# A change to a kernel

A Trainium2 kernel in Tile. Each change is traced through the code before it is run; then its result is given, and at the end why.

## The inputs

From the reference program:

~~~python
D_MODEL = 1024
BATCH = 1
SEQ = 2048
DEPTH = 2
CHUNK = 64
HEAD_DIM = 64
D_MIX = D_MODEL
A_WIDTH = D_MIX // 4
R_WIDTH = 3 * D_MIX // 8
F_WIDTH = 3 * D_MIX // 8
A_GROUPS = A_WIDTH // HEAD_DIM
R_HEADS = R_WIDTH // HEAD_DIM
F_HEADS = F_WIDTH // HEAD_DIM
A_BLOCK = 128
Q_BLOCK = 128
ROPE_THETA = 10000.0
EPS = 1e-6
A_COLS = 3 * A_WIDTH
R_COLS = 4 * R_WIDTH
F_COLS = 4 * F_WIDTH + F_HEADS
D_IN = A_COLS + R_COLS + F_COLS
kernel_name = "hybrid_gmlp_retention_fox_block"
_drawn_inputs = setup_inputs
def setup_inputs(seed: int = 0) -> dict:
    key = jax.random.key(seed)
    ks = jax.random.split(key, 9)
    f32 = jnp.float32
    x = jax.random.normal(ks[0], (BATCH, SEQ, D_MODEL), f32)
    pre_gain = 1.0 + 0.02 * jax.random.normal(ks[1], (DEPTH, D_MODEL), f32)
    post_gain = 1.0 + 0.02 * jax.random.normal(ks[2], (DEPTH, D_MODEL), f32)
    w_in = jax.random.normal(ks[3], (DEPTH, D_MODEL, D_IN), f32) * (D_MODEL ** -0.5)
    b_forget = 3.0 + 0.5 * jax.random.normal(ks[4], (DEPTH, F_HEADS), f32)
    a_norm_gain = 1.0 + 0.02 * jax.random.normal(ks[5], (DEPTH, A_GROUPS, HEAD_DIM), f32)
    a_spatial_w = jax.random.normal(ks[6], (DEPTH, A_GROUPS, A_BLOCK, A_BLOCK), f32) * (A_BLOCK ** -0.5)
    a_spatial_b = 1.0 + 0.02 * jax.random.normal(ks[7], (DEPTH, A_GROUPS, A_BLOCK), f32)
    w_out = jax.random.normal(ks[8], (DEPTH, D_MIX, D_MODEL), f32) * (D_MIX ** -0.5)
    return {"x": x, "pre_gain": pre_gain, "post_gain": post_gain, "w_in": w_in,
            "b_forget": b_forget, "a_norm_gain": a_norm_gain, "a_spatial_w": a_spatial_w,
            "a_spatial_b": a_spatial_b, "w_out": w_out}
def setup_inputs(seed=0):
    import zlib
    import numpy as np
    out = dict(_drawn_inputs(seed))
    spreads = {}
    factors = {}
    for name, (base, spread) in spreads.items():
        noise = np.random.default_rng([zlib.crc32(name.encode()), seed]).standard_normal(out[name].shape)
        drawn = base * np.exp(spread * noise) if base else spread * noise
        out[name] = __import__('jax').numpy.asarray(drawn.astype(out[name].dtype))
    for name, factor in factors.items():
        out[name] = (out[name] * factor).astype(out[name].dtype)
    return out
~~~

## The kernel

This version passes the check below.

~~~python
from contextlib import ExitStack
import numpy as np
import concourse.bass as bass
import concourse.tile as tile
from concourse import mybir
from concourse._compat import with_exitstack
from concourse.masks import make_identity
F32 = mybir.dt.float32
F32R = mybir.dt.float32r
AF = mybir.ActivationFunctionType
ALU = mybir.AluOpType
AX = mybir.AxisListType
PSUM = bass.MemoryType.PSUM
DRAM = bass.MemoryType.DRAM
P = 128
SEQ = 2048
DM = 1024
NT = SEQ // P
KT = DM // P
HD = 64
NSB = 4
EPS = 1e-6
BIG = 1e30
NU = 27
LEAD = 20
PRE = 14
TLEAD = 3
POOL_EVERY = 4
NS = 2
class Background:
    def __init__(self):
        self.active = []
    def add(self, gen):
        try:
            next(gen)
            self.active.append(gen)
        except StopIteration:
            pass
    def tick(self):
        for gen in list(self.active):
            try:
                next(gen)
            except StopIteration:
                self.active.remove(gen)
    def drain(self):
        while self.active:
            self.tick()
def wait(n):
    for _ in range(n):
        yield
@with_exitstack
def trunk(ctx, tc, a, out):
    nc = tc.nc
    mm = nc.tensor.matmul
    depth = a["w_in"].shape[0]
    const = ctx.enter_context(tc.tile_pool(name="const", bufs=1))
    dram = ctx.enter_context(tc.tile_pool(name="dram", bufs=1, space=DRAM))
    ps = ctx.enter_context(tc.tile_pool(name="ps", bufs=1, space=PSUM))
    big = ctx.enter_context(tc.tile_pool(name="big", bufs=4))
    tp = ctx.enter_context(tc.tile_pool(name="tp", bufs=2))
    up = ctx.enter_context(tc.tile_pool(name="up", bufs=NU))
    ctx.enter_context(tc.manual_schedule())
    bg = Background()
    def U(name, dt=F32):
        return up.tile([P, 1024], dt, name=name, tag="u")
    BANKS = {"S": (512, NS), "B": (512, 6 - NS), "D": (512, 2)}
    def bank(name, tag):
        n, bufs = BANKS[tag]
        return ps.tile([P, n], F32, name=name, tag=tag, bufs=bufs)
    def big_tile(name, dt=F32):
        return big.tile([P, KT, 512], dt, name=name, tag="big")
    def small(name, shape, bufs=4):
        return tp.tile(shape, F32, name=name, tag=name, bufs=bufs)
    def heads(ap):
        return ap.rearrange("p (h d) -> p h d", d=HD)
    ident = const.tile([P, P], F32, name="ident")
    make_identity(nc, ident)
    mhalf = const.tile([P, 2], F32, name="mhalf")
    nc.vector.memset(mhalf, -0.5)
    def load_const(name, shape, src):
        t = const.tile(shape, F32, name=name)
        nc.sync.dma_start(out=t, in_=src)
        return t
    def bcast(src, n, tag):
        t = const.tile([P, n], F32, name=tag, tag=tag)
        nc.sync.dma_start(out=t, in_=src.partition_broadcast(P))
        return t
    def load_gain(src):
        t = U("gain")
        nc.sync.dma_start(out=t, in_=src.partition_broadcast(P))
        return t
    def load_x(src):
        x = U("x")
        nc.sync.dma_start(out=x, in_=src)
        return x
    def rstd_of(pieces, junk):
        ss = small("ss", [P, 2])
        rs = small("rs", [P, 1])
        for i, (ap, c) in enumerate(pieces):
            nc.scalar.activation(out=junk[:, c], in_=ap, func=AF.Square, accum_out=ss[:, i:i + 1])
        sm = ss[:, 0:1]
        if len(pieces) == 2:
            nc.gpsimd.tensor_tensor(out=rs, in0=ss[:, 0:1], in1=ss[:, 1:2], op=ALU.add)
            sm = rs
        nc.gpsimd.tensor_scalar(out=rs, in0=sm, scalar1=1.0 / DM, scalar2=EPS, op0=ALU.mult, op1=ALU.add)
        nc.gpsimd.tensor_tensor(out=rs, in0=rs, in1=mhalf[:, 0:1], op=ALU.pow)
        return rs
    def norm(x, gain, hT, t, lag, tag):
        h = U("h")
        rs = rstd_of([(x, slice(0, DM))], h)
        nc.vector.scalar_tensor_tensor(out=h, in0=x, scalar=rs, in1=gain, op0=ALU.mult, op1=ALU.mult)
        yield from wait(lag)
        for g in range(2):
            pt = bank("pt", tag)
            for k in range(4):
                kk = 4 * g + k
                nc.tensor.transpose(pt[:, k * P:(k + 1) * P], h[:, kk * P:(kk + 1) * P], ident)
            nc.scalar.copy(out=hT[t // 4][:, 4 * g:4 * g + 4, (t % 4) * P:(t % 4 + 1) * P],
                           in_=pt.rearrange("p (k c) -> p k c", c=P))
            if g == 0:
                yield
    def split(src, on_pool=False):
        t = U("HL", F32R)
        n = 1
        for d in src.shape[1:]:
            n *= d
        H, L = t[:, 0:n], t[:, 512:512 + n]
        v = (lambda ap: ap) if len(src.shape) == 2 else (lambda ap: ap.rearrange("p (k c) -> p k c", c=src.shape[2]))
        nc.scalar.copy(out=v(H), in_=src)
        eng = nc.gpsimd if on_pool else nc.vector
        eng.tensor_tensor(out=v(L), in0=src, in1=v(H), op=ALU.subtract)
        return H, L
    def weight_gen(pieces, dst, pool=lambda k: True):
        pend = []
        for k in range(KT + 2):
            if k < KT:
                if k % 2 == 0:
                    f2 = U("wf")
                f = f2[:, (k % 2) * 512:(k % 2 + 1) * 512]
                off = 0
                for src, w in pieces:
                    ap = src[k]
                    o_ = f[:, off:off + w]
                    if len(ap.shape) == 3:
                        o_ = o_.rearrange("p (c e) -> p c e", c=ap.shape[1])
                    nc.sync.dma_start(out=o_, in_=ap)
                    off += w
                pend.append(f[:, :off])
            if k > 1:
                dst.append(split(pend[k - 2], on_pool=pool(k)))
            yield
    def in_proj(l, hT, w0, next_norm):
        w_in = a["w_in"][l].rearrange("(k p) e -> k p e", p=P)
        rz = w_in[:, :, 768:2304].rearrange("k p (c e) -> k p c e", c=4)
        az = w_in[:, :, 0:768].rearrange("k p (c e) -> k p c e", c=3)
        chunks = [("v", [(w_in[:, :, 3072:3456], 384), (w_in[:, :, 3840:3846], 6)]),
                  ("g", [(w_in[:, :, 3456:3840], 384)]),
                  ("q", [(w_in[:, :, 2304:2688], 384)]), ("k", [(w_in[:, :, 2688:3072], 384)])]
        chunks += [(("a", m), [(az[:, :, :, m * P:(m + 1) * P], 384)]) for m in range(2)]
        chunks += [(("r", m), [(rz[:, :, :, m * P:(m + 1) * P], 512)]) for m in range(3)]
        W = [w0] + [[] for _ in chunks[1:]]
        qk = [[dram.tile([2, 2, HD, SEQ], F32, name=f"qk{l}{w}{m}") for m in range(3)] for w in range(2)]
        vscr = dram.tile([SEQ, 6, P], F32, name=f"vscr{l}")
        cscr = dram.tile([6, SEQ], F32, name=f"cscr{l}")
        gscr = [dram.tile([512, 384], F32, name=f"gscr{l}{s}") for s in range(NSB)]
        y = [dram.tile([512, DM], F32, name=f"y{l}{s}") for s in range(NSB)]
        lg = const.tile([P, 6, NT], F32, name="lg", tag="lg")
        bf = bcast(a["b_forget"][l], 6, "bf")
        qbds = tp.tile([P, 2, 2, P], F32, name="qbds", tag="qbds", bufs=1)
        nc.gpsimd.memset(qbds, 0.0)
        def qk_post(which, m, b, z):
            zt = U("zHL", F32R)
            zH, zL = zt[:, 0:512], zt[:, 512:1024]
            if which == 0:
                nc.scalar.activation(out=zH, in_=z, func=AF.Copy, scale=-0.125)
                nc.vector.scalar_tensor_tensor(out=zL, in0=z, scalar=-0.125, in1=zH, op0=ALU.mult, op1=ALU.subtract)
            else:
                nc.scalar.copy(out=zH, in_=z)
                nc.vector.tensor_tensor(out=zL, in0=z, in1=zH, op=ALU.subtract)
            for e in range(2):
                for i, zz in enumerate((zH, zL)):
                    nc.sync.dma_start(out=qk[which][m][e, i, :, b * 512:(b + 1) * 512],
                                      in_=zz[e * HD:(e + 1) * HD, :].bitcast(F32))
        def qk_chunks(hs):
            for which in range(2):
                ci = 2 + which
                for b in range(4):
                    nxt = []
                    wg = None
                    for m in range(3):
                        z = bank("z", "D")
                        c = slice(m * P, (m + 1) * P)
                        if m == 0 and b == 3:
                            wg = weight_gen(chunks[ci + 1][1], W[ci + 1], lambda k: k % 3 > 0)
                            next(wg)
                            next(wg)
                        for k in range(KT):
                            wH, wL = W[ci][k]
                            H, L = hs[k]
                            mm(z, lhsT=wH[:, c], rhs=H, start=(k == 0), stop=False)
                            mm(z, lhsT=wH[:, c], rhs=L, start=False, stop=False)
                            mm(z, lhsT=wL[:, c], rhs=H, start=False, stop=(k == KT - 1))
                            if m == 2 and (which, b) != (1, 3):
                                nxt.append(split(hT[(b + 1) % 4][:, k]))
                            elif m == 2 and k == 4:
                                nxt = token_split(0)
                            if wg and (m == 2 or (k % 4 == 3 and len(W[ci + 1]) < 4)):
                                next(wg, None)
                            bg.tick()
                        qk_post(which, m, b, z)
                    hs = nxt
            return hs
        def v_post(t, z):
            vv = tp.tile([P, 6, 2, HD], F32R, name="vv", tag="w3", bufs=3)
            zv = heads(z[:, 0:384])
            nc.scalar.copy(out=vv[:, :, 0], in_=zv)
            nc.vector.tensor_tensor(out=vv[:, :, 1], in0=zv, in1=vv[:, :, 0], op=ALU.subtract)
            nc.vector.tensor_tensor(out=lg[:, :, t], in0=z[:, 384:390], in1=bf, op=ALU.add)
            nc.sync.dma_start(out=vscr[t * P:(t + 1) * P].rearrange("p h d -> p (h d)"),
                              in_=vv.rearrange("p h i d -> p (h i d)").bitcast(F32))
            if t == NT - 1:
                yield from cum_forget()
            yield
        def cum_forget():
            lgf = lg.rearrange("p h t -> p (h t)")
            e1 = tp.tile([P, 96], F32, name="e1", tag="at")
            nc.scalar.activation(out=e1, in_=lgf, func=AF.Abs)
            nc.scalar.activation(out=e1, in_=e1, func=AF.Exp, scale=-1.0)
            nc.scalar.activation(out=e1, in_=e1, func=AF.Ln, bias=1.0)
            nc.vector.scalar_tensor_tensor(out=lgf, in0=lgf, scalar=0.0, in1=e1, op0=ALU.min, op1=ALU.subtract)
            yield from wait(16)
            pt = bank("ct", "B")
            nc.tensor.transpose(pt[:96, :P], lgf, ident)
            lt = tp.tile([96, P], F32, name="lt", tag="at")
            nc.scalar.copy(out=lt, in_=pt[:96, :P])
            cs = tp.tile([96, P], F32, name="cs", tag="kT")
            nc.vector.tensor_tensor_scan(out=cs, data0=lt, data1=lt, initial=0.0, op0=ALU.add, op1=ALU.bypass)
            yield from wait(4)
            pt = bank("ct2", "B")
            mm(pt[:96, 0:1], lhsT=tri, rhs=cs[:, P - 1:P])
            off = small("off", [96, 1], bufs=1)
            nc.scalar.copy(out=off, in_=pt[:96, 0:1])
            nc.vector.tensor_scalar(out=cs, in0=cs, scalar1=off, scalar2=None, op0=ALU.add)
            nc.sync.dma_start(out=cscr.rearrange("h (t p) -> (h t) p", p=P), in_=cs)
        def g_post(t, z):
            th = tp.tile([P, 384], F32, name="th", tag="w3", bufs=3)
            nc.scalar.activation(out=th, in_=z[:, :384], func=AF.Tanh, scale=0.5)
            nc.vector.scalar_tensor_tensor(out=th, in0=th, scalar=1.0, in1=z[:, :384],
                                           op0=ALU.add, op1=ALU.mult)
            nc.sync.dma_start(out=gscr[t // 4][(t % 4) * P:(t % 4 + 1) * P, :], in_=th)
            yield
        state = {}
        def r_post(m, t, z):
            if t == 0:
                state["s"] = tp.tile([P, P], F32, name="sbd", tag="sbd")
                nc.gpsimd.memset(state["s"], 0.0)
            sbd = state["s"]
            zc = z[:, 0:256].rearrange("p (c d) -> p c d", d=32)
            w3 = tp.tile([P, 4, 256], F32, name="w3", tag="w3", bufs=3)
            t1, t2, rot = w3[:, 0], w3[:, 1], w3[:, 2]
            half = lambda ap, i: ap.rearrange("p (c s d) -> p c s d", s=2, d=32)[:, :, i]
            bc = lambda tab, n: tab[:, t].unsqueeze(1).to_broadcast([P, n, 32])
            nc.vector.tensor_tensor(out=t1.rearrange("p (c d) -> p c d", d=32), in0=zc, in1=bc(cos, 8), op=ALU.mult)
            nc.vector.tensor_tensor(out=t2.rearrange("p (c d) -> p c d", d=32), in0=zc, in1=bc(sin, 8), op=ALU.mult)
            nc.gpsimd.tensor_tensor(out=half(rot, 0), in0=half(t1, 0), in1=half(t2, 1), op=ALU.subtract)
            nc.gpsimd.tensor_tensor(out=half(rot, 1), in0=half(t1, 1), in1=half(t2, 0), op=ALU.add)
            v = tp.tile([P, P], F32, name="v", tag="v")
            nc.scalar.copy(out=v, in_=z[:, 256:384])
            th = tp.tile([P, P], F32, name="rth", tag="rth")
            nc.scalar.activation(out=th, in_=z[:, 384:512], func=AF.Tanh, scale=0.5)
            g = tp.tile([P, P], F32, name="rg", tag="rg")
            nc.vector.scalar_tensor_tensor(out=g, in0=th, scalar=1.0, in1=z[:, 384:512], op0=ALU.add, op1=ALU.mult)
            kd = tp.tile([P, P], F32, name="kd", tag="kd")
            nc.gpsimd.tensor_tensor(out=heads(kd), in0=heads(rot[:, 128:256]),
                                    in1=kdec[:, 2 * m:2 * m + 2].unsqueeze(2).to_broadcast([P, 2, HD]), op=ALU.mult)
            yield from wait(4)
            pt = bank("pt", "B")
            nc.tensor.transpose(pt[:, 0:P], rot[:, 0:P], ident)
            nc.tensor.transpose(pt[:, P:2 * P], rot[:, P:2 * P], ident)
            kT = tp.tile([P, P], F32, name="kT", tag="kT")
            nc.scalar.copy(out=kT, in_=pt[:, P:2 * P])
            qbd = qbds[:, t % 2]
            nc.scalar.copy(out=qbd[0:HD, 0], in_=pt[0:HD, 0:P])
            nc.scalar.copy(out=qbd[HD:P, 1], in_=pt[HD:P, 0:P])
            qd = tp.tile([P, P], F32, name="qd", tag="qd")
            nc.vector.tensor_tensor(out=qd, in0=pt[:, 0:P], in1=qdec[:, m], op=ALU.mult)
            yield from wait(2)
            sc = bank("sc", "B")
            mm(sc[:, 0:256], lhsT=kT, rhs=qbd.rearrange("p h i -> p (h i)"))
            kv = sc[:, 256:384]
            if t < NT - 1:
                mm(kv, lhsT=kd, rhs=v)
            at = tp.tile([P, 2, P], F32, name="at", tag="at")
            nc.vector.tensor_tensor(out=at, in0=sc[:, 0:256].rearrange("p (h i) -> p h i", i=P),
                                    in1=dmat[:, 2 * m:2 * m + 2], op=ALU.mult)
            o = bank("o", "B")
            mm(o[:, 0:P], lhsT=qd, rhs=sbd, start=True, stop=False)
            yield from wait(2)
            mm(o[:, 0:HD], lhsT=at[:, 0], rhs=v[:, 0:HD], start=False, stop=False)
            mm(o[:, HD:P], lhsT=at[:, 1], rhs=v[:, HD:P], start=False, stop=True)
            if t < NT - 1:
                for e in range(2):
                    r = slice(e * HD, (e + 1) * HD)
                    nc.vector.scalar_tensor_tensor(out=sbd[r, r], in0=sbd[r, r], scalar=sdec[r, m:m + 1],
                                                   in1=kv[r, r], op0=ALU.mult, op1=ALU.add)
            yield
            mv = small("mv", [P, 2, 2])
            for e in range(2):
                bs = small("bs", [P, 6])
                nc.vector.bn_stats(out=bs, in_=o[:, e * HD:(e + 1) * HD])
                nc.vector.bn_aggr(out=mv[:, e], in_=bs)
            hr = small("hr", [P, 2])
            nc.gpsimd.tensor_scalar(out=hr, in0=mv[:, :, 1], scalar1=4.0, scalar2=4.0 * EPS, op0=ALU.mult, op1=ALU.add)
            nc.gpsimd.tensor_tensor(out=hr, in0=hr, in1=mhalf, op=ALU.pow)
            yield from wait(4)
            yr = tp.tile([P, P], F32, name="yr", tag="yr")
            for e in range(2):
                c = slice(e * HD, (e + 1) * HD)
                nc.vector.tensor_scalar(out=yr[:, c], in0=o[:, c], scalar1=mv[:, e, 0:1], scalar2=hr[:, e:e + 1],
                                        op0=ALU.subtract, op1=ALU.mult)
            nc.gpsimd.tensor_tensor(out=yr, in0=yr, in1=g, op=ALU.mult)
            yield
            nc.sync.dma_start(out=y[t // 4][(t % 4) * P:(t % 4 + 1) * P, 256 + m * P:256 + (m + 1) * P], in_=yr)
        def a_setup():
            ws = U("ws")
            wsT = ws[:, 0:512].rearrange("p (g i) -> p g i", g=4)
            ag = ws[:, 512:768]
            wsl = tp.tile([P, 512], F32, name="wsl", tag="w3", bufs=3)
            nc.sync.dma_start(out=wsl.rearrange("p (g j) -> p g j", g=4), in_=a["a_spatial_w"][l].rearrange("g i j -> i g j"))
            bs2 = const.tile([P, 4], F32, name="bs2", tag="bs2")
            nc.sync.dma_start(out=bs2, in_=a["a_spatial_b"][l].rearrange("g i -> i g"))
            nc.sync.dma_start(out=ag, in_=a["a_norm_gain"][l].rearrange("g d -> (g d)").partition_broadcast(P))
            state["ag"] = ag
            state["ws"] = wsT, bs2
            yield from wait(8)
            pt = bank("pt", "B")
            for gi in range(4):
                c = slice(gi * P, (gi + 1) * P)
                nc.tensor.transpose(pt[:, c], wsl[:, c], ident)
            nc.scalar.activation(out=ws[:, 0:512], in_=pt, func=AF.Copy, scale=0.5)
            for gi in range(4):
                nc.gpsimd.memset(wsT[64:128, gi, 0:64], 0.0)
            nc.gpsimd.tensor_scalar(out=bs2, in0=bs2, scalar1=0.5, scalar2=None, op0=ALU.mult)
        def a_post(m, t, z):
            s, r = divmod(t, 4)
            if r == 0:
                state["vu"] = U("vu")
            vn, ug = (state["vu"][:, i * 512:(i + 1) * 512].rearrange("p (e r d) -> p e r d", e=2, r=4) for i in range(2))
            uv = tp.tile([P, 256], F32, name="uv", tag="at")
            nc.scalar.activation(out=uv, in_=z[:, 0:256], func=AF.Gelu_apprx_tanh)
            th = tp.tile([P, P], F32, name="rth", tag="rth")
            nc.scalar.activation(out=th, in_=z[:, 256:384], func=AF.Tanh, scale=0.5)
            g = tp.tile([P, P], F32, name="rg", tag="rg")
            nc.vector.scalar_tensor_tensor(out=g, in0=th, scalar=1.0, in1=z[:, 256:384], op0=ALU.add, op1=ALU.mult)
            nc.gpsimd.tensor_tensor(out=ug[:, :, r], in0=heads(uv[:, 0:P]), in1=heads(g), op=ALU.mult)
            mv = small("mv", [P, 2, 2])
            for e in range(2):
                bs = small("bs", [P, 6])
                nc.vector.bn_stats(out=bs, in_=uv[:, P + e * HD:P + (e + 1) * HD])
                nc.vector.bn_aggr(out=mv[:, e], in_=bs)
            hr = small("hr", [P, 2])
            nc.gpsimd.tensor_scalar(out=hr, in0=mv[:, :, 1], scalar1=EPS, scalar2=None, op0=ALU.add)
            nc.gpsimd.tensor_tensor(out=hr, in0=hr, in1=mhalf, op=ALU.pow)
            yield from wait(3)
            for e in range(2):
                nc.vector.tensor_scalar(out=vn[:, e, r], in0=uv[:, P + e * HD:P + (e + 1) * HD],
                                        scalar1=mv[:, e, 0:1], scalar2=hr[:, e:e + 1],
                                        op0=ALU.subtract, op1=ALU.mult)
            nc.gpsimd.tensor_tensor(out=vn[:, :, r], in0=vn[:, :, r], in1=heads(state["ag"][:, m * P:(m + 1) * P]), op=ALU.mult)
            if r < 3:
                return
            yield from wait(3)
            wsT, bs2 = state["ws"]
            sc = bank("sc", "B")
            for e in range(2):
                mm(sc[:, e * 256:(e + 1) * 256], lhsT=wsT[:, 2 * m + e], rhs=vn[:, e].rearrange("p r d -> p (r d)"))
            yield
            ya = tp.tile([P, 512], F32, name="ya", tag="w3", bufs=3)
            for e in range(2):
                nc.vector.scalar_tensor_tensor(
                    out=ya.rearrange("p (r e d) -> p r e d", r=4, e=2)[:, :, e],
                    in0=sc[:, e * 256:(e + 1) * 256].rearrange("p (r d) -> p r d", d=HD),
                    scalar=bs2[:, 2 * m + e:2 * m + e + 1], in1=ug[:, e], op0=ALU.add, op1=ALU.mult)
            nc.sync.dma_start(out=y[s][:, m * P:(m + 1) * P].rearrange("(r p) c -> p r c", p=P),
                              in_=ya.rearrange("p (r c) -> p r c", r=4))
        def token_split(t):
            return [split(hT[t // 4][:, 4 * g:4 * g + 4, (t % 4) * P:(t % 4 + 1) * P]) for g in range(2)]
        loads = FoxLoads(l, qk, vscr, cscr)
        fx = None
        cur = token_split(0)
        for ci in (0, 1, 4, 5, 6, 7, 8):
            kind, pieces = chunks[ci]
            n = sum(w for _, w in pieces)
            wg = weight_gen(chunks[ci + 1][1], W[ci + 1]) if ci + 1 < len(chunks) else None
            last = ci == len(chunks) - 1
            if ci == 4:
                cur = qk_chunks(cur)
            if kind == ("a", 0):
                bg.add(a_setup())
            for t in range(NT):
                if wg and t >= 3:
                    next(wg, None)
                nxt = []
                z = bank("z", "D")
                if ci == 0 and next_norm:
                    next_norm(t)
                for k in range(KT):
                    H, L = cur[k // 4]
                    wH, wL = W[ci][k]
                    c = slice((k % 4) * P, (k % 4 + 1) * P)
                    mm(z[:, :n], lhsT=H[:, c], rhs=wH[:, :n], start=(k == 0), stop=False)
                    mm(z[:, :n], lhsT=H[:, c], rhs=wL[:, :n], start=False, stop=False)
                    mm(z[:, :n], lhsT=L[:, c], rhs=wH[:, :n], start=False, stop=(k == KT - 1))
                    if ci == 1 and t == NT - 1:
                        nxt.append(split(hT[0][:, k]))
                    elif k == 0 and not (last and t == NT - 1):
                        nxt = token_split((t + 1) % NT)
                    bg.tick()
                    if fx and k % 2 and fx.chunks < PRE and t >= 10:
                        fx.s_step()
                        loads.issue()
                        fx.e_step()
                cur = nxt
                if kind == "v":
                    bg.add(v_post(t, z))
                elif kind == "g":
                    bg.add(g_post(t, z))
                elif kind[0] == "r":
                    bg.add(r_post(kind[1], t, z))
                else:
                    bg.add(a_post(kind[1], t, z))
                if last:
                    if t == 3:
                        loads.kv(0)
                        loads.issue(2)
                    if t == 7:
                        loads.q(0)
                        loads.q(1)
                        loads.c(0)
                        loads.issue(4)
                        fx = Fox(loads, gscr, y)
                    if t == 8:
                        loads.kv(1)
                        loads.issue(2)
        bg.drain()
        return fx, y
    class FoxLoads:
        def __init__(self, l, qk, vscr, cscr):
            self.qk, self.vscr, self.cscr = qk, vscr, cscr
            self.K, self.V, self.Q, self.C = {}, {}, {}, {}
            self.queue = []
        def kv(self, h):
            if h >= 6:
                return
            m, e = divmod(h, 2)
            t = big_tile("kv", F32R)
            K = t[:, 0:4].rearrange("p c n -> p (c n)")
            V = t[:, 4:8].rearrange("p c (b d) -> p (c b) d", d=P)
            self.queue.append((K, self.qk[1][m][e].rearrange("i d t -> (i d) t")))
            self.queue.append((V, self.vscr[:, h].rearrange("(t p) d -> p t d", p=P)))
            self.K[h], self.V[h] = K, V
        def q(self, u):
            if u >= 6 * NSB:
                return
            h, s = divmod(u, NSB)
            m, e = divmod(h, 2)
            t = U("q", F32R).rearrange("p (i n) -> p i n", i=2)
            for d in range(2):
                self.queue.append((t[d * HD:(d + 1) * HD], self.qk[0][m][e, :, :, s * 512:(s + 1) * 512].rearrange("i d n -> d i n")))
            self.Q[u] = t[:, 0], t[:, 1]
        def issue(self, n=1):
            for _ in range(min(n, len(self.queue))):
                o, i = self.queue.pop(0)
                nc.gpsimd.dma_start(out=o, in_=i)
        def c(self, h):
            if h >= 6:
                return
            self.C[h] = []
            for b in range(2):
                t = U("cbc")
                nc.sync.dma_start(out=t, in_=self.cscr[h, b * 1024:(b + 1) * 1024].partition_broadcast(P))
                self.C[h].append(t)
    class Fox:
        def __init__(self, loads, gscr, y):
            self.ld, self.gscr, self.y = loads, gscr, y
            self.S = [(h, s, r, c) for h in range(6) for s in range(NSB) for r in range(4) for c in range(s + 1)]
            self.V = [(h, s, j) for h in range(6) for s in range(NSB) for j in range(4 * s + 4)]
            self.si = 0
            self.chunks = 0
            self.cols = 0
            self.vcols = 0
            self.vi = 0
            self.ti = 0
            self.rows = {}
            self.exps = []
            self.den = {}
            self.rd = {}
            self.T = {}
            self.o2 = {}
            self.low = None
            self.cbds = {}
            self.diag = [(h, s, r) for h in range(6) for s in range(NSB) for r in range(4)]
        def cbd_step(self):
            if not self.diag:
                return
            h, s, r = self.diag.pop(0)
            n = (r + 1) * P
            cbd = tp.tile([P, 512], F32, name="cbd", tag="w3", bufs=3)
            nc.gpsimd.affine_select(out=cbd[:, :n], in_=self.ld.C[h][s // 2][:, (s % 2) * 512:(s % 2) * 512 + n],
                                    pattern=[[-1, n]], compare_op=ALU.is_ge, fill=BIG, base=r * P, channel_multiplier=1)
            self.cbds[h, s, r] = cbd
        def s_step(self):
            if self.si >= len(self.S):
                return
            h, s, r, c = self.S[self.si]
            self.si += 1
            self.chunks += 1
            self.cols += 512 if c < s else (r + 1) * P
            if (r, c) == (0, 0):
                self.ld.issue(len(self.ld.queue))
                self.ld.q(4 * h + s + 2)
                if s == 3:
                    self.wide = [big_tile("rows") for _ in range(2)]
            K, Q = self.ld.K[h], self.ld.Q[4 * h + s]
            n = 512 if c < s else (r + 1) * P
            qc = slice(r * P, (r + 1) * P)
            if c == 0:
                if r == 0:
                    self.den[h, s] = small("den", [P, 4, 2], bufs=6)
                self.prev = 3e38
                if (h, s, r) not in self.cbds:
                    self.cbd_step()
            S = bank("S", "S")
            kc = slice(c * 512, c * 512 + n)
            mm(S[:, :n], lhsT=Q[0][:, qc], rhs=K[:, kc], start=True, stop=False)
            mm(S[:, :n], lhsT=Q[1][:, qc], rhs=K[:, kc], start=False, stop=True)
            if c % 2 == 0 and c < s:
                if s == 3:
                    self.tile = self.wide[r // 2][:, 4 * (r % 2) + c:4 * (r % 2) + c + 2].rearrange("p a n -> p (a n)")
                else:
                    self.tile = U("row")
                row = self.tile[:, 0:512]
            elif c % 2:
                row = self.tile[:, 512:1024]
            elif r % 2 == 0:
                self.shared = U("row")
                row = self.shared[:, 0:512]
            else:
                row = self.shared[:, 512:1024]
            cb = self.cbds.pop((h, s, r)) if c == s else self.ld.C[h][c // 2][:, (c % 2) * 512:(c % 2 + 1) * 512]
            mn = small("mn", [P, 1], bufs=12)
            nc.vector.tensor_tensor_reduce(out=row[:, :n], in0=S[:, :n], in1=cb[:, :n],
                                           scale=1.0, scalar=self.prev, op0=ALU.add, op1=ALU.min, accum_out=mn)
            self.prev = mn
            self.rows[h, s, r, c] = row
            if c % 2:
                self.exps.append([self.tile[:, :512 + n], None, self.den[h, s][:, r, c // 2:c // 2 + 1]])
            elif c == s:
                self.exps.append([row[:, :n], None, self.den[h, s][:, r, c // 2:c // 2 + 1]])
            if c == s:
                for e in self.exps:
                    e[1] = e[1] or mn
                self.cbd_step()
        def e_step(self):
            if self.exps and self.exps[0][1] is not None:
                row, mn, den = self.exps.pop(0)
                nc.scalar.activation(out=row, in_=row, func=AF.Exp, scale=-1.0, bias=mn, accum_out=den)
        def t_step(self):
            if self.ti >= len(self.V):
                return
            h, s, j = self.V[self.ti]
            r0 = max(0, j - 4 * s)
            c0 = r0 * P
            T = bank("T", "B")
            for r in range(r0, 4):
                nc.tensor.transpose(T[:, r * P:(r + 1) * P], self.rows[h, s, r, j // 4][:, (j % 4) * P:(j % 4 + 1) * P], ident)
            t = U("PHL", F32R)
            PH, PL = t[:, 0:512], t[:, 512:1024]
            if POOL_EVERY and self.ti % POOL_EVERY == POOL_EVERY - 1:
                Ts = U("Ts")
                nc.scalar.copy(out=Ts[:, c0:512], in_=T[:, c0:])
                nc.gpsimd.tensor_scalar(out=PH[:, c0:], in0=Ts[:, c0:512], scalar1=1.0, scalar2=0.0, op0=ALU.mult, op1=ALU.add)
                nc.gpsimd.tensor_tensor(out=PL[:, c0:], in0=Ts[:, c0:512], in1=PH[:, c0:], op=ALU.subtract)
                self.T[self.ti] = PH, PL
                self.ti += 1
                return
            nc.scalar.copy(out=PH[:, c0:], in_=T[:, c0:])
            self.low = lambda: nc.vector.tensor_tensor(out=PL[:, c0:], in0=T[:, c0:], in1=PH[:, c0:], op=ALU.subtract)
            self.T[self.ti] = PH, PL
            self.ti += 1
        def l_step(self):
            if self.low:
                self.low()
            self.low = None
        def v_step(self):
            h, s, j = self.V[self.vi]
            m, e = divmod(h, 2)
            PH, PL = self.T.pop(self.vi)
            c0 = max(0, j - 4 * s) * P
            if j == 0:
                self.acc = bank("acc", "D")
            V = self.ld.V[h]
            mm(self.acc[:, c0:], lhsT=V[:, j], rhs=PH[:, c0:], start=(j == 0), stop=False)
            mm(self.acc[:, c0:], lhsT=V[:, j], rhs=PL[:, c0:], start=False, stop=(j == 4 * s + 3))
            self.vi += 1
            if j == 4 * s + 3:
                bg.add(self.finish(h, s, self.acc))
        def finish(self, h, s, acc):
            m, e = divmod(h, 2)
            if e == 0 and s % 2 == 0:
                self.o2[s // 2] = U("o2")
            o2 = self.o2[s // 2][:, (s % 2) * 512:(s % 2 + 1) * 512]
            yield
            lo = tp.tile([HD, 512], F32, name="lo", tag="w3", bufs=3)
            nc.scalar.copy(out=lo, in_=acc[HD:P, :])
            nc.vector.tensor_tensor(out=o2[e * HD:(e + 1) * HD], in0=acc[0:HD, :], in1=lo, op=ALU.add)
            if e == 0:
                self.rd[s] = small("rd", [P, 2, 4], bufs=6)
            rd = self.rd[s]
            den = self.den.pop((h, s))
            nc.vector.tensor_reduce(out=rd[:, e], in_=den[:, :, 0:s // 2 + 1], op=ALU.add, axis=AX.X)
            if e == 0:
                return
            nc.gpsimd.tensor_scalar(out=rd, in0=rd, scalar1=2.0, scalar2=None, op0=ALU.mult)
            gy = U("gy")
            g, yf = gy[:, 0:512], gy[:, 512:1024]
            nc.sync.dma_start(out=g.rearrange("p (r c) -> p r c", c=P),
                              in_=self.gscr[s][:, m * P:(m + 1) * P].rearrange("(r p) c -> p r c", p=P))
            yield
            yield
            yield
            nc.vector.reciprocal(out=rd, in_=rd)
            T = bank("oT", "B")
            for r in range(4):
                nc.tensor.transpose(T[:, r * P:(r + 1) * P], o2[:, r * P:(r + 1) * P], ident)
            yield
            q4 = lambda ap: ap.rearrange("p (r e d) -> p r e d", e=2, d=HD)
            nc.vector.tensor_tensor(out=q4(yf), in0=q4(T), in1=rd.rearrange("p e r -> p r e").unsqueeze(3).to_broadcast([P, 4, 2, HD]),
                                    op=ALU.mult)
            nc.gpsimd.tensor_tensor(out=yf, in0=yf, in1=g, op=ALU.mult)
            yield
            nc.sync.dma_start(out=self.y[s][:, 640 + m * P:640 + (m + 1) * P].rearrange("(r p) c -> p r c", p=P),
                              in_=yf.rearrange("p (r c) -> p r c", c=P))
    def fox(fx):
        ld = fx.ld
        while fx.exps and fx.exps[0][1] is not None:
            fx.e_step()
        for _ in range(TLEAD):
            fx.l_step()
            fx.t_step()
        for i, (h, s, j) in enumerate(fx.V):
            fx.e_step()
            if len(fx.exps) > 3:
                fx.e_step()
            fx.l_step()
            n = 0
            while n < 2 and fx.si < len(fx.S) and fx.cols < fx.vcols + LEAD * 512:
                fx.s_step()
                n += 1
            fx.vcols += 512 - max(0, j - 4 * s) * P
            fx.t_step()
            fx.v_step()
            ld.issue()
            bg.tick()
            if s == 0 and j == 3 and h > 0:
                ld.kv(h + 1)
            if s == 1 and j == 3:
                ld.c(h + 1)
            yield i
    def out_weights(l, dst):
        w = a["w_out"][l].rearrange("(k p) e -> k p e", p=P)
        pend = []
        for k in range(2 * KT + 2):
            if k < 2 * KT:
                if k % 2 == 0:
                    f = U("wf")
                    nc.sync.dma_start(out=f, in_=w[k // 2])
                pend.append(f[:, (k % 2) * 512:(k % 2 + 1) * 512])
            if k > 1:
                dst.append(split(pend[k - 2], on_pool=k % 3 > 0))
            yield
    def out_proj(l, y, W, x_src, x_dst, hT, next_w):
        post = load_gain(a["post_gain"][l])
        pre = load_gain(a["pre_gain"][l + 1]) if hT is not None else None
        def load_y(t):
            yt = U("y")
            nc.sync.dma_start(out=yt, in_=y[t // 4][(t % 4) * P:(t % 4 + 1) * P, :])
            return yt
        def y_T(ys, g):
            T = bank("yT", "B")
            for k in range(4):
                kk = 4 * g + k
                nc.tensor.transpose(T[:, k * P:(k + 1) * P], ys[:, kk * P:(kk + 1) * P], ident)
            return split(T)
        def o_post(t, wide):
            x = load_x(x_src(t))
            o = U("o")
            rs = rstd_of(wide, o)
            yield
            for ap, c in wide:
                nc.vector.scalar_tensor_tensor(out=o[:, c], in0=ap, scalar=rs, in1=post[:, c], op0=ALU.mult, op1=ALU.mult)
            nc.vector.tensor_tensor(out=o, in0=o, in1=x, op=ALU.add)
            nc.sync.dma_start(out=x_dst(t), in_=o)
            if hT is not None:
                yield
                yield from norm(o, pre, hT, t, 8, "B")
        ys = load_y(0)
        yield
        nys = load_y(1)
        cur = []
        for g in range(2):
            cur.append(y_T(ys, g))
            yield
        ys = nys
        yield
        wg = None
        for t in range(NT):
            oo = [bank("oo", "DS"[t % 2]) for _ in range(2)]
            wide = [(oo[g], slice(g * 512, (g + 1) * 512)) for g in range(2)]
            nxt = []
            if t == NT - 1 and next_w:
                wg = weight_gen(*next_w, lambda k: k % 3 > 0)
                next(wg)
                next(wg)
            for k in range(KT):
                H, L = cur[k // 4]
                c = slice((k % 4) * P, (k % 4 + 1) * P)
                w = W[2 * k], W[2 * k + 1]
                for x, i, first, last in ((H, 0, True, False), (H, 1, False, False), (L, 0, False, True)):
                    for g in range(2):
                        mm(oo[g], lhsT=x[:, c], rhs=w[g][i], start=(k == 0 and first), stop=(k == KT - 1 and last))
                if t + 1 < NT and k in (3, 4):
                    nxt.append(y_T(ys, k - 3))
                    if k == 4 and t + 2 < NT:
                        ys = load_y(t + 2)
                if wg:
                    next(wg, None)
                bg.tick()
            cur = nxt
            bg.add(o_post(t, wide))
    x_src = lambda t: a["x"][t * P:(t + 1) * P, :]
    pg = load_gain(a["pre_gain"][0])
    hT = [big_tile(f"hT{b}") for b in range(4)]
    W0 = []
    first_w = lambda l: [(a["w_in"][l].rearrange("(k p) e -> k p e", p=P)[:, :, 3072:3456], 384),
                         (a["w_in"][l].rearrange("(k p) e -> k p e", p=P)[:, :, 3840:3846], 6)]
    xq = {}
    def next_norm(t):
        if t + 4 < NT:
            xq[t + 4] = load_x(x_src(t + 4))
        if t + 3 < NT:
            bg.add(norm(xq.pop(t + 3), pg, hT, t + 3, 10, "B"))
    for t in range(4):
        xq[t] = load_x(x_src(t))
    gens = [norm(xq.pop(t), pg, hT, t, 1, "B") for t in range(3)]
    wg = weight_gen(first_w(0), W0, lambda k: k % 3 > 0)
    for g in gens:
        next(g)
        next(wg)
    for g in gens:
        for i in range(3):
            next(g, None)
            next(wg, None)
    for _ in wg:
        pass
    cos = load_const("cos", [P, NT, 32], a["cos"].rearrange("(t p) d -> p t d", p=P))
    sin = load_const("sin", [P, NT, 32], a["sin"].rearrange("(t p) d -> p t d", p=P))
    dmat = load_const("dmat", [P, 6, P], a["dmat"].rearrange("h j i -> j h i"))
    qdec = load_const("qdec", [P, 3, P], a["qdec"].rearrange("m p i -> p m i"))
    kdec = load_const("kdec", [P, 6], a["kdec"])
    sdec = load_const("sdec", [P, 3], a["sdec"])
    tri = load_const("tri", [96, 96], a["tri"])
    for l in range(depth):
        fx, y = in_proj(l, hT, W0, next_norm if l == 0 else None)
        W = []
        og = out_weights(l, W)
        for i in fox(fx):
            if i >= len(fx.V) - 22:
                next(og, None)
            if l == depth - 1 and i == len(fx.V) - 4:
                op = out_proj(l, y, W, x_src, lambda t: out[t * P:(t + 1) * P, :], None, None)
            elif i == len(fx.V) - 4:
                x1 = [dram.tile([P, DM], F32, name=f"x{l}{t}") for t in range(NT)]
                hT = [big_tile(f"hT{b}") for b in range(4)]
                W0 = []
                nw = first_w(l + 1)
                op = out_proj(l, y, W, x_src, lambda t, x1=x1: x1[t], hT, (nw, W0))
                x_src = lambda t, x1=x1: x1[t]
            if i >= len(fx.V) - 4:
                next(op)
        for _ in og:
            pass
        for _ in op:
            pass
        if l == depth - 1:
            bg.drain()
def tables():
    f = np.float32
    half = 32
    inv = f(10000.0) ** (-np.arange(half, dtype=f) / f(half))
    ang = np.arange(SEQ, dtype=f)[:, None] * inv[None, :]
    lg = np.log(1.0 - np.exp2(-5.0 - np.arange(6)))
    i = np.arange(P)
    allowed = (i[:, None] // 64) <= (i[None, :] // 64)
    dmat = np.exp(lg[:, None, None] * np.abs(i[:, None] - i[None, :])) * allowed * 0.125
    qd = np.exp(lg[:, None] * (i + 1.0)) * 0.125
    qdec = np.repeat(qd[:, None, :], HD, axis=1).reshape(3, P, P)
    kdec = np.exp(lg[None, :] * (P - 1.0 - i)[:, None])
    sdec = np.repeat(np.exp(lg * P).reshape(3, 2).T, HD, axis=0)
    c = np.arange(96)
    tri = (c[:, None] // NT == c[None, :] // NT) & (c[:, None] < c[None, :])
    t = dict(cos=np.cos(ang), sin=np.sin(ang), dmat=dmat, qdec=qdec, kdec=kdec, sdec=sdec, tri=tri)
    return {k: np.ascontiguousarray(v, dtype=f) for k, v in t.items()}
def kernel(**inputs):
    import concourse.bacc as bacc
    from concourse.bass_utils import run_bass_kernel_spmd
    arrays = {k: np.ascontiguousarray(v) for k, v in inputs.items()}
    b, s, d = arrays["x"].shape
    arrays["x"] = arrays["x"].reshape(s, d)
    arrays.update(tables())
    nc = bacc.Bacc("TRN2", target_bir_lowering=False, num_devices=1)
    a = {k: nc.dram_tensor(k, v.shape, mybir.dt.from_np(v.dtype), kind="ExternalInput").ap()
         for k, v in arrays.items()}
    out = nc.dram_tensor("out", (s, d), F32, kind="ExternalOutput").ap()
    with tile.TileContext(nc) as tc:
        trunk(tc, a, out)
    r = run_bass_kernel_spmd(nc, [arrays], core_ids=[0])
    return np.asarray(r.results[0]["out"]).reshape(b, s, d)
~~~

## The check

Each version is built for the chip and then run in the instruction-level simulator with its race detector on. The run must end, and the outputs must be finite and agree with the reference within bounds. A version can fail by a data race, a semaphore race, a deadlock, NaN or inf, wrong values, a read of memory that it has not written, or a refusal by the build. The simulator fills memory that was never written with NaN and refuses most reads of bytes that still belong to an earlier tile. Tile gives a tile its slot at its first write; tiles of one tag take their slots in the order in which the code first writes them, while other ready work may be reordered; a deadlock over slots is found when the kernel is built.

## Change 1, to the kernel above

~~~diff
--- before.py
+++ after.py
@@ -613,6 +613,7 @@
             yield
             lo = tp.tile([HD, 512], F32, name="lo", tag="w3", bufs=3)
             nc.scalar.copy(out=lo, in_=acc[HD:P, :])
+            yield
             nc.vector.tensor_tensor(out=o2[e * HD:(e + 1) * HD], in0=acc[0:HD, :], in1=lo, op=ALU.add)
             if e == 0:
                 self.rd[s] = small("rd", [P, 2, 4], bufs=6)
@@ -628,9 +629,8 @@
                               in_=self.gscr[s][:, m * P:(m + 1) * P].rearrange("(r p) c -> p r c", p=P))
             yield
             yield
-            yield
             nc.vector.reciprocal(out=rd, in_=rd)
-            T = bank("oT", "B")
+            T = bank("oT", "D")
             for r in range(4):
                 nc.tensor.transpose(T[:, r * P:(r + 1) * P], o2[:, r * P:(r + 1) * P], ident)
             yield
@@ -715,7 +715,7 @@
         yield
         wg = None
         for t in range(NT):
-            oo = [bank("oo", "DS"[t % 2]) for _ in range(2)]
+            oo = [bank("oo", "SD"[t % 2]) for _ in range(2)]
             wide = [(oo[g], slice(g * 512, (g + 1) * 512)) for g in range(2)]
             nxt = []
             if t == NT - 1 and next_w:
~~~

### Trace

1. Hunks in order.
 - `finish`: a `yield` between the ACT copy to `lo` (tag w3, 3 slots) and the DVE add reading `acc` (tag D, 2 banks) and `lo`.
 - `finish`: one `yield` fewer after the `gy` load, and `oT` moves from tag B (4 banks) to D.
 - `out_proj`: `oo` takes S on even t and D on odd t. All shapes stay [128, 512].

2. When does each part of `finish` run? Let i0 be the iteration with `j == 4 * s + 3`. `bg.add` runs up to the first yield, and the tick of i0 copies `lo`. The tick of i0+1 does the add, `den` reduce and `gy`; i0+2 passes; i0+3 does reciprocal and transposes; i0+4 does `yf`. Before the change the reciprocal also fell on i0+3. The late part keeps its place.

3. Can `oT` find a D bank? acc(n+1) is first written in `v_step` of i0+1, taking the second bank. The add reading acc(n) is issued in that iteration's tick. At i0+3, `oT` takes acc(n)'s bank, whose readers are already issued. For the shortest successor (s=0, four trips) acc(n+2) starts at i0+5, after `yf` read `oT` at i0+4. acc(n+1) is still held then, so exactly two banks serve. For s=1, 2, 3 the successor comes later. This closes in the fox loop.

4. Does `lo` starve w3? In i0+1 at most two `s_step` calls run before the add, each making at most one new `cbd` after its current one is read. `lo` plus two new tiles is three, so even strict rotation would not need `lo`'s slot first. `den`, 6 slots, is held one trip longer. At the end of (h,3) the lead of 20*512 = 10240 columns exceeds 1280+3328+5376 = 9984, so live ones are (h,3) and (h+1,0..3): five. It fits.

5. Late reads of Python state: `self.rd[s]` and `self.den` are now taken at i0+1. `rd[s]` is next replaced a head later, and `den` is keyed by (h,s). `o2` is bound before the first yield. These stay the intended tiles.

6. Layer tail: finish(5,3) copies `lo` in the last fox trip; its add comes at t=0, k=0, after the first `oo` matmuls. Those now use S, whose last readers, the reduces in `s_step`, are issued. `oT` is written at t=0, k=2 in D, after the add at k=0. t=1 takes both D banks after `yf` at k=3. Later pairs reuse a tag two tokens on; `o_post` reads at the next token's k=0. Closed.

7. What follows t=15? "SD"[1] is D, so both D banks hold `oo` of t=15. In layer 0 there is no `bg.drain()` after `op`. `o_post`'s first part issues only the squares; the two `scalar_tensor_tensor` reads wait for the next tick. That tick is in layer 1's `in_proj` at t=0, k=0, after `mm(z[:, :n], ...)` has named a D tile. Previously t=15 used S and this did not arise. Is it a cycle?

8. Follow the dependencies. z's matmul waits for an `oo` release, hence the DVE reads. Those need `rs` (squares on ACT, then Pool), `post` and `oo`. Before them on DVE stand the differences of `token_split(0)` and `token_split(1)`, which read `hT[0]` and ACT copies, not z. Their u slots: W0 8, two token pairs 4, pre and post 2, `o` and `x` 2, `h` 1, about 17 of 27, with W released by t=15 matmuls already ahead on PE. Nothing on ACT, DVE or Pool before the reads needs z, so PE stalls and resumes. The engines are independent per the Trainium skill's architecture page. Only a builder granting slots strictly in global program order would see a deadlock; a blocked first write on PE leaves ready work on the other engines free to proceed.

9. The last layer ends with `bg.drain()`, which issues the reads at t=15. Operands remain legal: PE writes PSUM, DVE reads one PSUM input in the add (`lo` is in SBUF) and in `yf`. Accumulation groups never share a bank while open.

10. The values computed are unchanged, and tracked accesses order the banks. The riskiest point is z's first write over `oo` of t=15; it is closed by the `o_post` reads depending on nothing after z. The forecast is a pass, with a build deadlock over D as the remaining risk.

Verdict before the run: it passes the check (chance of passing: 62 in 100).

### Result

The version passed the check.

## Why change 1 passed

A near version deadlocked:

~~~text
DeadlockException: Deadlock detected!
Tile oT_13163 (needed by I-13164, InstMatmult from kernel.py::637) is waiting for a slot of tag 'D' of pool 'ps' (bufs=2); all of that tag's slots are held by oo_13107, oo_13108.
If the tiles on a line above must be live at the same time, raise bufs= for their tag or give some of them another tag.
  line 827, in kernel: with tile.TileContext(nc) as tc:
~~~

From that version to this one:

~~~diff
--- before.py
+++ after.py
@@ -619,5 +619,4 @@
                 self.rd[s] = small("rd", [P, 2, 4], bufs=6)
             rd = self.rd[s]
-            yield
             den = self.den.pop((h, s))
             nc.vector.tensor_reduce(out=rd[:, e], in_=den[:, :, 0:s // 2 + 1], op=ALU.add, axis=AX.X)
@@ -629,5 +628,4 @@
             nc.sync.dma_start(out=g.rearrange("p (r c) -> p r c", c=P),
                               in_=self.gscr[s][:, m * P:(m + 1) * P].rearrange("(r p) c -> p r c", p=P))
-            yield
             yield
             yield
@@ -718,5 +716,5 @@
         wg = None
         for t in range(NT):
-            oo = [bank("oo", "DS"[t % 2]) for _ in range(2)]
+            oo = [bank("oo", "SD"[t % 2]) for _ in range(2)]
             wide = [(oo[g], slice(g * 512, (g + 1) * 512)) for g in range(2)]
             nxt = []
~~~

The tightest place is the layer's end. `finish(5,3)` is added in the last fox trip, so its `oT` transposes are issued by `bg.tick()` inside `out_proj` at t=0 (k=2 here), ahead of the remaining `oo` matmuls of that token on PE. The line that keeps this right is `oo = [bank("oo", "SD"[t % 2]) for _ in range(2)]`: t=0 takes the two S banks, so `oT` gets a D bank that no `oo` holds, and t=1 takes both D banks only after `yf` has read `oT` (k=3).

The near version had `"DS"[t % 2]`. At t=0 its two `oo` tiles fill both D slots. They are released only by `o_post`, added after the k loop, and its reads need matmuls issued behind `oT`. That is the message: `oT_13163` waits for tag D, "held by oo_13107, oo_13108".

The rule is from code and message: under `tc.manual_schedule()`, a tile must not wait for a slot whose release needs work behind it on the same in-order PE stream. The price of the swap is that t=15 now holds D when the next layer's `z` is written. That wait is no cycle: the late `scalar_tensor_tensor` reads of `oo` need nothing from `z`.

In the kernel before change 1, `"DS"` was safe because `oT` was in tag B.

On a chip. No chip run of this version is shown, and a pass in the simulator leaves that open.

The trace in hindsight. The forecast was right. Step 6 decided it: `oo` of t=0 on S, `oT` on D at k=2, `yf` at k=3 before t=1 takes both D banks. Recounted: the reciprocal falls on i0+3 before and after the change; 1280+3328+5376 = 9984, below 10240, so five live `den` tiles of six; a four-trip successor puts acc(n+2) at i0+5, after `yf` at i0+4. Step 8 left one doubt, that slots might be granted strictly in program order so that `z` over `oo` of t=15 would stop the build. The pass settles that this wait resolves. Step 6 did not spell out that the opposite letter order would close a cycle at t=0.

To carry over. When a PSUM tile moves to another tag, follow the last deferred generator into the next phase and list which tiles hold that tag there. Under `tc.manual_schedule()`, if they fill all its slots and their release needs matmuls written behind the moved tile's first write on PE, the build deadlocks.
